# A change to a kernel

A Trainium2 kernel in raw Bass. Each change is traced through the code before it is run; then its result is given, and at the end why.

## The inputs

From the reference program:

~~~python
D_MODEL = 1024
BATCH = 1
SEQ = 2048
DEPTH = 2
DEC_BATCH = 8
DEC_SEQ = 8
PAST_LEN = 8192
PAGE_SIZE = 128
ATTN_HEADS = 8
KV_HEADS = 2
HEAD_DIM = 64
Q_PER_KV = ATTN_HEADS // KV_HEADS
ATTN_WIDTH = ATTN_HEADS * HEAD_DIM
KV_WIDTH = KV_HEADS * HEAD_DIM
WINDOW = 128
ROPE_THETA = 10000.0
HG_HEADS = 4
HG_DK = 128
HG_DV = 128
HG_KW = HG_HEADS * HG_DK
HG_VW = HG_HEADS * HG_DV
HG_CHUNK = 64
MIX_WIDTH = ATTN_WIDTH + HG_VW
IN_COLS = 2 * ATTN_WIDTH + 2 * KV_WIDTH + 2 * HG_KW + 2 * HG_VW
PLE_DIM = 256
DN_ALPHA = (2 * DEPTH) ** 0.25
DN_BETA = (8 * DEPTH) ** -0.25
NORM_EPS = 1e-5
NEG_INF = -1e30
kernel_name = 'hymba_swa_sink_hgrn2_deepnorm_decode_step'
_drawn_inputs = setup_inputs
def setup_inputs(seed: int = 0) -> dict:
    key = jax.random.key(seed)
    ks = jax.random.split(key, 20)
    cache_w = min(WINDOW, PAST_LEN)
    f32 = jnp.float32
    col_scale = jnp.concatenate([
        jnp.ones((ATTN_WIDTH + KV_WIDTH,), f32),
        jnp.full((KV_WIDTH,), DN_BETA, f32),
        jnp.ones((ATTN_WIDTH + 2 * HG_KW,), f32),
        jnp.full((HG_VW,), DN_BETA, f32),
        jnp.ones((HG_VW,), f32)])
    w_in = jax.random.normal(ks[7], (DEPTH, D_MODEL, IN_COLS), f32) * D_MODEL ** -0.5 * col_scale
    return {
        'x_prompt': jax.random.normal(ks[0], (BATCH, SEQ, D_MODEL), f32),
        'x_sample': jax.random.normal(ks[1], (DEC_BATCH, DEC_SEQ, D_MODEL), f32),
        'cache_k_win': jax.random.normal(ks[2], (DEPTH, DEC_BATCH, cache_w, KV_HEADS, HEAD_DIM), f32),
        'cache_v_win': jax.random.normal(ks[3], (DEPTH, DEC_BATCH, cache_w, KV_HEADS, HEAD_DIM), f32),
        'state_hgrn': 0.3 * jax.random.normal(ks[4], (DEPTH, DEC_BATCH, HG_HEADS, HG_DK, HG_DV), f32),
        'p_prompt': jax.random.normal(ks[5], (DEPTH, BATCH, SEQ, PLE_DIM), f32),
        'p_sample': jax.random.normal(ks[6], (DEPTH, DEC_BATCH, DEC_SEQ, PLE_DIM), f32),
        'w_in': w_in,
        'attn_sinks': 0.5 * jax.random.normal(ks[8], (DEPTH, ATTN_HEADS), f32),
        'attn_norm_g': 1.0 + 0.02 * jax.random.normal(ks[9], (DEPTH, ATTN_WIDTH), f32),
        'hg_lb_logits': 0.5 * jax.random.normal(ks[10], (DEPTH, HG_KW), f32),
        'hg_norm_g': 1.0 + 0.02 * jax.random.normal(ks[11], (DEPTH, HG_VW), f32),
        'w_out': jax.random.normal(ks[12], (DEPTH, MIX_WIDTH, D_MODEL), f32) * MIX_WIDTH ** -0.5 * DN_BETA,
        'ln_g': 1.0 + 0.02 * jax.random.normal(ks[13], (DEPTH, D_MODEL), f32),
        'ln_b': 0.02 * jax.random.normal(ks[14], (DEPTH, D_MODEL), f32),
        'w_ple_proj': jax.random.normal(ks[15], (DEPTH, PLE_DIM, D_MODEL), f32) * PLE_DIM ** -0.5,
        'w_ple_gate': jax.random.normal(ks[16], (DEPTH, D_MODEL, D_MODEL), f32) * D_MODEL ** -0.5,
    }
def setup_inputs(seed=0):
    import zlib
    import numpy as np
    out = dict(_drawn_inputs(seed))
    spreads = {}
    factors = {'attn_sinks': 8.0, 'attn_norm_g': 8.0, 'hg_norm_g': 8.0}
    for name, (base, spread) in spreads.items():
        noise = np.random.default_rng([zlib.crc32(name.encode()), seed]).standard_normal(out[name].shape)
        drawn = base * np.exp(spread * noise) if base else spread * noise
        out[name] = __import__('jax').numpy.asarray(drawn.astype(out[name].dtype))
    for name, factor in factors.items():
        out[name] = (out[name] * factor).astype(out[name].dtype)
    return out
~~~

## The kernel

This version passes the check below. Parts that the changes do not touch are left out, as marked.

~~~python
from contextlib import ExitStack
import numpy as np
import concourse.bass as bass
from concourse import mybir
F32 = mybir.dt.float32
F32R = mybir.dt.float32r
BF16 = mybir.dt.bfloat16
I32 = mybir.dt.int32
ALU = mybir.AluOpType
ACT = mybir.ActivationFunctionType
AX = mybir.AxisListType
P = 128
DEPTH = 2
D = 1024
KC = D // P
SEQ = 2048
DEC_BATCH, DEC_SEQ = 8, 8
DEC = DEC_BATCH * DEC_SEQ
NT = SEQ // P + 1
PAIRS = (NT - 1) // 2
# ... lines 21 to 26 left out
GH, DK = 4, 128
# ... lines 28 to 31 left out
PC = PLE // P
# ... lines 33 to 35 left out
SCALE = HD ** -0.5
TINY = 2.0 ** -60
LEVELS = (64, 32, 16, 8, 4, 2, 1)
NEAR = 32
# ... lines 40 to 47 stand in the diff
    level_mm level_prod level_sub level_took ln_in logf_done lsig_done m_high m_in m_split max_done
    late_done mix_ps mix_st0 mix_st1 ms_done nmax_done normed o_done pT_act pT_dve pT_ps p_high p_in
# ... lines 50 to 57 left out
    def __init__(self, sem, begun=0):
        self.sem, self.begun = sem, begun
    def at(self, value):
        return self.sem, value + self.begun
def following_phase(S, counts):
    return {n: Signal(signal.sem, signal.begun + counts.get(n, 0)) for n, signal in S.items()}
def wait(eng, signal, value):
    if not isinstance(value, int) or value > 0:
        eng.wait_ge(*signal.at(value))
# ... lines 67 to 81 left out
def counted(value, names):
    return {n: value for n in names.split()}
ATTENTION_COUNTS = {
    **counted(NT, "x_split x_high z_kv z_q z_g rope_mul rope_sum v_copied v_moved qkT_ps qkT_sb scores_done pv_done squared"),
    **counted(NT, "ms_done rstd_done scaled gate_done tanh_done gT_ps uT_out"),
    **counted(NT - 1, "attnT_done summed ssq_ps"),
# ... lines 88 to 94 stand in the diff
    **counted(NT, "x_split x_high z_q z_f z_g z_v zqf_sb qf_ps act_abs act_exp act_ln qT_sb lsig_done kx_done bounds_done gap_done"),
    **counted(NT, "gap_exp gap_ln logf_done sum_done sig_done gate_done k_exp v_copied khx_done ends_exp ends_prod near_done"),
# ... lines 97 to 109 stand in the diff
        self.chunks, self.arrived, self.counts, self.rows, self.gain = chunks, arrived, counts, rows, gain
        self.apart = apart
        if apart:
            self.sections = []
            with ExitStack() as space:
                for k, size in enumerate((apart, chunks - apart)):
                    shape = [P, size, cols]
                    with nc.sbuf_tensor(f"{name}_whole{k}", shape, F32) as whole:
# ... lines 118 to 123 left out
        with ExitStack() as space:
            self.low = space.enter_context(nc.sbuf_tensor(name + "_low", shape, F32R))
            self.high = space.enter_context(nc.sbuf_tensor(name + "_high", shape, F32R))
            self.beside = {n: space.enter_context(nc.sbuf_tensor(name + "_" + n, shape, dt)) for n, shape, dt in beside}
    def of(self, c):
        if not self.apart:
            return self.whole[:, c, :], self.low[:, c, :], self.high[:, c, :]
        section, c = (self.sections[0], c) if c < self.apart else (self.sections[1], c - self.apart)
        return [t[:, c, :] for t in section]
# ... lines 133 to 138 stand in the diff
    def round(self, act, S, layer, c):
        act.wait_ge(self.arrived[c], self.counts(c, layer))
        whole, _, high = self.of(c)
        act.activation(high, whole, ACT.Copy,
                       scale=1.0 if self.gain(c) is None else self.gain(c)).then_inc(S["w_high"].sem, 1)
    def remainder(self, eng, S, c):
        whole, low, high = self.of(c)
        high = high.bitcast(F32)
        split = S["w_split"].sem
        eng.wait_ge(*S["w_high"].at(c + 1))
        if self.gain(c) is None:
            eng.tensor_tensor(low, whole, high, ALU.subtract).then_inc(split, 1)
        else:
            eng.scalar_tensor_tensor(out=low, in0=whole, scalar=self.gain(c), in1=high, op0=ALU.mult,
                                     op1=ALU.subtract).then_inc(split, 1)
    def ready(self, pe, S, c):
        pe.wait_ge(*S["w_split"].at(c + 1))
# ... lines 156 to 166 left out
        self.layer, self.dram, self.S, self.weights = layer, dram, S, weights
# ... lines 168 to 172 left out
        S = self.S
        sp.dma_start(self.raw[n][:, :, :], self.dram["xT0" if self.layer == 0 else "xT1"][token_tile(n)])\
            .then_inc((S["x_in0"], S["x_in1"])[n].sem, 16)
    def split_high(self, act, n):
        S = self.S
        act.wait_ge(*(S["x_in0"], S["x_in1"])[n].at(16))
        if n == 0:
            for q in range(4):
                part = act.activation(quarter(self.xh[0][:, :, :], q), strided(self.raw[0][:, :, :], q), ACT.Copy)
        else:
            part = act.activation(self.xh[n][:, :, :], self.raw[n][:, :, :], ACT.Copy)
        part.then_inc(S["x_high"].sem, 1)
    def split_low(self, eng, n):
        S = self.S
# ... lines 187 to 195 left out
        S, w = self.S, self.weights
# ... lines 197 to 204 left out
        S, w = self.S, self.weights
# ... lines 206 to 210 left out
class OutputLead:
# ... lines 212 to 215 left out
            def sb(name, shape, dt=F32):
                return space.enter_context(nc.sbuf_tensor(f"o{layer}_" + name, shape, dt))
# ... lines 218 to 222 left out
            sb("between", [P, 24])
# ... lines 224 to 229 left out
        self.layer, self.dram, self.S, self.weights = layer, dram, S, weights
        raw1, high1, low1 = second
        self.raw, self.high, self.low = (self.mraw, raw1), (mh, high1), (ml, low1)
# ... lines 233 to 239 left out
        for to, name in ((self.ln_g, "ln_g"), (self.ln_b, "ln_b")):
            sp.dma_start(to[:, :], self.dram[name][self.layer].partition_broadcast(P)).then_inc(self.S["ln_in"].sem, 16)
    def split_high(self, act, n):
        act.wait_ge(*self.S["m_in"].at(16 * n + 16))
        wait(act, self.S["mix_ps"], n - 1)
        act.activation(self.high[n % 2][:, :, :], self.raw[n % 2][:, :, :], ACT.Copy).then_inc(self.S["m_high"].sem, 1)
# ... lines 246 to 249 left out
            .then_inc(self.S["m_split"].sem, 1)
# ... lines 251 to 257 left out
    def mix(self, pe, n, c):
# ... lines 259 to 265 stand in the diff
                                low[:, :, half], (c,), c == 0, c == KC - 1)
        if c == KC - 1:
            mm.then_inc(S["mix_ps"].sem, 1)
class AttentionLead:
    def __init__(self, layer, dram, S, weights):
        self.layer, self.dram, self.S, self.weights = layer, dram, S, weights
        self.xh, self.xl = weights.beside["xh0"], weights.beside["xl0"]
    def load(self, sp, first, last):
        self.weights.load(sp, self.dram, self.layer, first, last)
    def round(self, act, first, last):
        for c in range(first, last):
            self.weights.round(act, self.S, self.layer, c)
    def remainder(self, dve, first, last):
        for c in range(first, last):
            self.weights.remainder(dve, self.S, c)
    def split_high(self, act, turned):
        act.activation(self.xh[:, :, :].rearrange("p c t -> p (c t)"), turned[:, :], ACT.Copy).then_inc(self.S["x_high"].sem, 1)
    def split_low(self, dve, turned):
        dve.wait_ge(*self.S["x_high"].at(1))
# ... lines 285 to 291 stand in the diff
            return ctx.enter_context(nc.sbuf_tensor(f"a{layer}_" + name, shape, dt))
        def ps(name, cols):
            return ctx.enter_context(nc.psum_tensor(f"a{layer}_" + name, [P, cols], F32))
# ... lines 295 to 325 left out
        q_dec = qT[:, 0:2, :].rearrange("p a (b h t) -> p (a b) h t", h=4, t=DEC_SEQ)
# ... lines 327 to 334 stand in the diff
                sp.dma_start(xraw[k][:, :, :], dram["xT0" if layer == 0 else "xT1"][token_tile(n)])\
                        .then_inc((S["x_in0"], S["x_in1"])[k].sem, 16)
            def store_mix(j, k):
                n = 2 * j + k
                sp.wait_ge(*S["uT_out"].at(n + 1))
                for s in range(KV):
                    for e in range(2):
                        of, to = slice(HD * s, HD * s + HD), slice(HD * e, HD * e + HD)
# ... lines 343 to 349 left out
                sp.dma_start(to[:, :, :], table[:, :, :]).then_inc(S["tables_in"].sem, 16)
            for to, table in ((behind, dram["masks"][:, 1, 0:P]), (ahead, dram["masks"][:, 2, 0:P]),
                              (dec_rows, dram["masks"][:, 3, :])):
                sp.dma_start(to[:, :], table).then_inc(S["tables_in"].sem, 16)
# ... lines 354 to 365 left out
                sp.dma_start(vn[:, b, :], v[0][rows, :]).then_inc(S["vn_in"].sem, 16)
# ... lines 367 to 369 left out
            for c in range(4):
                for g in range(4):
                    b = 4 * (c % 2) + g
                    to = dram["regroup"][b * DEC_SEQ:(b + 1) * DEC_SEQ, (c // 2) * 256:(c // 2 + 1) * 256]
# ... lines 374 to 378 left out
# ... lines 379 to 389 stand in the diff
# ... lines 390 to 401 left out
# ... lines 402 to 407 stand in the diff
# ... lines 408 to 450 left out
        def _(act):
            def split_high(j, k):
                n = 2 * j + k
                act.wait_ge(*(S["x_in0"], S["x_in1"])[k].at(16 * j + 16))
                wait(act, S["z_g"], n - 1)
                act.activation(xh[k][:, :, :], xraw[k][:, :, :], ACT.Copy).then_inc(S["x_high"].sem, 1)
# ... lines 457 to 486 left out
            def exps(j, k):
                n = 2 * j + k
                for s in range(KV):
# ... lines 490 to 492 left out
                    for h in range(4 * s, 4 * s + 4):
                        act.activation(probs[:, h, :], scores[:, h, own], ACT.Exp, bias=nmax[:, h:h + 1],
                                       scale=SCALE, accum_out=rowsum[:, h:h + 1])
# ... lines 496 to 504 left out
            if layer == 0:
# ... lines 506 to 508 left out
                for c in range(KC):
                    weights.round(act, S, layer, c)
            split_high(0, 1)
# ... lines 512 to 521 stand in the diff
            act.activation(kcT[:, :, :], SC[:, 1024:2048], ACT.Copy).then_inc(S["kcT_sb"].sem, 1)
# ... lines 523 to 552 left out
            rest(j, 0)
# ... lines 554 to 562 stand in the diff
            rest(PAIRS - 1, 1)
# ... lines 564 to 574 left out
        def _(dve):
# ... lines 576 to 662 left out
            def gated(j, k):
# ... lines 664 to 667 left out
                dve.tensor_tensor(mixT[k][:, :, :].rearrange("p j t -> p (j t)"),
                                  attnT[:, :, :].rearrange("p j t -> p (j t)"), T[:, :], ALU.mult)\
# ... lines 670 to 675 stand in the diff
                dve.wait_ge(*prior["yT_st"].at(16 * NT))
            dve.tensor_scalar(nsink[:, :], C["sinks"][:, layer, :], -1.0, None, ALU.mult).then_inc(S["sink_done"].sem, 1)
# ... lines 678 to 690 left out
                                     op0=ALU.is_ge, op1=ALU.add).then_inc(S["masks_done"].sem, 1)
            dve.wait_ge(*S["masks_done"].at(1))
            dve.tensor_scalar(sides[:, 1, :], sides[:, 0, :], -1.0, 1.0, ALU.mult, ALU.add).then_inc(S["masks_done"].sem, 1)
# ... lines 694 to 715 left out
            dve.tensor_scalar(ms[:, :], ssq[:, :], 4.0 / AW, 4.0 * EPS, ALU.mult, ALU.add).then_inc(S["ms_done"].sem, 1)
            dve.wait_ge(*S["rstd_done"].at(1))
            dve.scalar_tensor_tensor(out=u[:, :], in0=attn[:, :], scalar=rstd[:, 0:1], in1=gate[0][:, :],
# ... lines 719 to 739 stand in the diff
# ... lines 740 to 906 left out
            def step(j, k):
                transpose_qk(j, k)
                z_kv(j + k, 1 - k)
                sum_squares(j - 1 + k, 1 - k)
                score(j, k)
                z_q(j + k, 1 - k)
                transpose_gate(j - 1 + k, 1 - k)
                z_g(j + k, 1 - k, 0)
                transpose_probs(j, k)
                z_g(j + k, 1 - k, 1)
                values(j, k)
# ... lines 918 to 951 left out
def recurrence_phase(nc, block, layer, C, dram, S, weights, following, first_part, lead, given, prior):
    wh, wl = weights.high, weights.low
    with ExitStack() as ctx:
        def sb(name, shape, dt=F32):
            return ctx.enter_context(nc.sbuf_tensor(f"r{layer}_" + name, shape, dt))
# ... lines 957 to 1001 left out
        def _(sp):
# ... lines 1003 to 1016 left out
            def store_state(b, k):
# ... lines 1018 to 1024 stand in the diff
            sp.wait_ge(*prior["mix_st0"].at(64 * (PAIRS + 1)))
            sp.wait_ge(*prior["mix_st1"].at(64 * PAIRS))
# ... lines 1027 to 1044 left out
                store_mix(n)
# ... lines 1046 to 1075 stand in the diff
                pool.wait_ge(*S["x_high"].at(n + 1))
                wait(pool, S["z_v"], n - 1)
                pool.tensor_tensor(xl[k][:, :, :], xraw[:, :, :], xh[k][:, :, :].bitcast(F32),
                                   ALU.subtract).then_inc(S["x_split"].sem, 1)
# ... lines 1080 to 1143 left out
        def _(act):
            def split_high(n, k):
                wait(act, S["x_in0"], 16 * n)
                wait(act, S["z_v"], n - 1)
                act.activation(xh[k][:, :, :], xraw[:, :, :], ACT.Copy).then_inc(S["x_high"].sem, 1)
# ... lines 1149 to 1177 left out
            def middle(n, levels, after=lambda l: None):
                for l, h in enumerate(levels):
                    act.wait_ge(*S["level_sub"].at(passed(n) + l + 1))
                    act.activation(E[l % 2][:, :], E[l % 2][:, :], ACT.Exp).then_inc(S["level_exp"].sem, 1)
                    if l == 5:
                        copy_uT(n - 1)
                    after(l)
                act.wait_ge(*S["khx_done"].at(n + 1))
                wait(act, S["o_done"], n)
                if first(n):
                    for j in range(2):
                        act.activation(dec_s[:, :, 4 * j:4 * j + 4], G[:, :, DEC_SEQ * j + DEC_SEQ - 1::32], ACT.Exp)
                else:
                    wait(act, S["state_done"], n)
                    act.activation(decay[:, :], G[:, :, P - 1], ACT.Exp)
                act.activation(kh[:, :, :], kh[:, :, :], ACT.Exp)
                act.activation(qG[:, :, :], G[:, :, :], ACT.Exp).then_inc(S["ends_exp"].sem, 1)
# ... lines 1195 to 1240 left out
            def step(n, k, last=False):
# ... lines 1242 to 1261 stand in the diff
            step(1, 1)
            step(2, 0)
            with act.Fori(2, PAIRS) as j:
                step(2 * j - 1, 1)
# ... lines 1266 to 1276 stand in the diff
            copy_khT(n)
            squares(n)
# ... lines 1279 to 1285 stand in the diff
                dve.scalar_tensor_tensor(out=lsig[:, :, :].rearrange("p a c -> p (a c)"), in0=FG[:, :], scalar=0.0,
                                         in1=expo[:, :, :].rearrange("p a c -> p (a c)"), op0=ALU.min,
                                         op1=ALU.subtract).then_inc(S["lsig_done"].sem, 1)
# ... lines 1289 to 1298 left out
                    dve.tensor_scalar(expo[:, 0, c], lsig[:, 0, c], C["log_rest"][:, g:g + 1], C["log_lb"][:, g:g + 1],
                                      ALU.add, ALU.min)
                    op = dve.tensor_scalar(expo[:, 1, c], lsig[:, 0, c], C["log_rest"][:, g:g + 1],
                                           C["log_lb"][:, g:g + 1], ALU.add, ALU.max)
# ... lines 1303 to 1309 stand in the diff
                wait(dve, S["ends_exp"], n)
# ... lines 1311 to 1342 left out
            def take_near(n, levels):
                dve.wait_ge(*S["level_took"].at(passed(n) + len(levels)))
# ... lines 1345 to 1351 stand in the diff
                    sample_rows(sample)
                NLEV = len(levels)
# ... lines 1354 to 1371 left out
                if first(n):
                    g8 = flat(G).rearrange("p (b t) -> p b t", t=DEC_SEQ)
                    dve.tensor_tensor(flat(kh).rearrange("p (b t) -> p b t", t=DEC_SEQ),
                                      g8[:, :, DEC_SEQ - 1:DEC_SEQ].to_broadcast([P, GW // DEC_SEQ, DEC_SEQ]), g8,
                                      ALU.subtract).then_inc(S["khx_done"].sem, 1)
                else:
                    wait(dve, S["khT_ps"], n)
# ... lines 1379 to 1386 stand in the diff
# ... lines 1387 to 1414 left out
            dve.tensor_copy(C["log_rest"][:, :], C["log_bounds"][:, layer, 1, :])
# ... lines 1416 to 1418 left out
            for g in range(GH):
                scan = dve.tensor_tensor_scan(G[:, g, :], resets[:, :, :].rearrange("p b t -> p (b t)"),
                                              lsig[:, 0, g * P:(g + 1) * P], 0.0, ALU.mult, ALU.add)
# ... lines 1422 to 1428 stand in the diff
            def step(n, k, sample=None):
                middle(n, k, LEVELS, sample=sample)
                front(n + 1, 1 - k)
# ... lines 1432 to 1435 left out
            with dve.Fori(6, PAIRS) as j:
# ... lines 1437 to 1451 stand in the diff
        def _(pe):
# ... lines 1453 to 1629 left out
            mm.then_inc(S["low_read"].sem, 1)
# ... lines 1631 to 1649 left out
# ... lines 1650 to 1676 stand in the diff
# ... lines 1677 to 1679 left out
def output_phase(nc, block, layer, C, dram, S, weights, lead, first_part, prior):
    more = layer < DEPTH - 1
    with ExitStack() as ctx:
        def ps(name):
            return ctx.enter_context(nc.psum_tensor(f"o{layer}_" + name, [P, D], F32))
        first = first_part
# ... lines 1686 to 1690 left out
        MX, HT, GT, PL = first_part.MX, first_part.HT, ps("GT"), ps("PL")
# ... lines 1692 to 1713 left out
            def step(n, k):
                load_row(n + 2)
                load_p(n + 2)
                store_y(n, k)
                load_m(n + 3)
                if not (isinstance(n, int) and n == 0):
                    store_yT(n - 1)
# ... lines 1721 to 1749 left out
                    .then_inc(S["m_split"].sem, 1)
# ... lines 1751 to 1771 left out
            def step(n, k):
                if not (isinstance(n, int) and n == 0):
                    split_m(n + 2, k)
                root(n + 1)
                affine(n + 1, 1 - k)
                split_p(n + 1)
# ... lines 1778 to 1787 left out
        def _(act):
# ... lines 1789 to 1791 left out
                act.activation(mh[k][:, :, :], mraw[:, :, :], ACT.Copy).then_inc(S["m_high"].sem, 1)
# ... lines 1793 to 1800 left out
            def gate_tanh(n):
                act.wait_ge(*S["gate_ps"].at(n + 1))
                wait(act, S["y_done"], n)
                act.activation(th[:, :], GT[:, :], ACT.Tanh, scale=0.5).then_inc(S["tanh_done"].sem, 1)
            def copy_yT(n):
                if not more:
                    return
# ... lines 1808 to 1818 stand in the diff
                    split_m(*split)
                if not (isinstance(n, int) and n == 0):
                    copy_yT(n - 1)
                gate_tanh(n)
                split_p(n + 1)
# ... lines 1824 to 1851 left out
        def _(dve):
# ... lines 1853 to 1877 left out
            def embed(n, k):
                dve.wait_ge(*S["tanh_done"].at(n + 1))
                dve.wait_ge(*S["ple_ps"].at(n + 1))
                dve.scalar_tensor_tensor(out=th[:, :], in0=th[:, :], scalar=1.0, in1=PL[:, :], op0=ALU.add,
                                         op1=ALU.mult).then_inc(S["blend"].sem, 1)
                dve.wait_ge(*S["blend"].at(n + 1))
                dve.scalar_tensor_tensor(out=hb[k][:, :], in0=th[:, :], scalar=0.5, in1=hb[k][:, :],
                                         op0=ALU.mult, op1=ALU.add).then_inc(S["y_done"].sem, 1)
# ... lines 1886 to 1896 stand in the diff
                norm(n + 1, 1 - k)
                embed(n, k)
# ... lines 1899 to 1913 left out
        def _(pe):
# ... lines 1915 to 1924 left out
            def mix(n, half, k):
                if half == 0:
                    pe.wait_ge(*S["m_high"].at(n + 1))
                    pe.wait_ge(*S["m_split"].at(n + 1))
                    wait(pe, S["h_sum"], 1 if isinstance(n, int) and n == 2 else n)
                mm = product((MX, halves[half]), mh[k], ml[k], mixing, KC)
                if half == 1:
                    mm.then_inc(S["mix_ps"].sem, 1)
# ... lines 1933 to 1964 left out
                t.then_inc(S["yT_ps"].sem, 1)
            def step(n, k, mixes=True):
                if mixes:
                    mix(n + 1, 0, 1 - k)
                turn_h(n, k)
                if mixes:
                    mix(n + 1, 1, 1 - k)
                if not (isinstance(n, int) and n == 0):
                    turn_y(n - 1, 1 - k)
                gate(n)
                ple(n)
# ... lines 1976 to 1978 left out
            product((MX, halves[1]), mh[0], ml[0], mixing, KC, 4, KC).then_inc(S["mix_ps"].sem, 1)
# ... lines 1980 to 1991 stand in the diff
# ... lines 1992 to 1999 left out
class Constants:
    def __init__(self, C, dram, S, sb):
        self.C, self.dram, self.S = C, dram, S
        self.logits, self.top, self.e = sb("logits", [P, DEPTH, GH]), sb("c_top", [P, GH]), sb("c_e", [P, DEPTH, GH])
        self.total, self.inverse, self.lb = sb("total", [P, GH]), sb("inverse", [P, GH]), sb("lb", [P, GH])
        self.rest, self.first = sb("rest", [P, GH]), sb("first", [P, GH])
        self.bounds, self.none = sb("bounds", [P, DEPTH, 2, GH]), sb("none", [P, DEPTH, GH])
        self.done = 0
    def load(self, act):
        C, dram, S = self.C, self.dram, self.S
        act.dma_start(C["ident"][:, :], dram["ident"][:, :]).then_inc(S["const_in"].sem, 16)
        act.dma_start(C["sinks"][:, :, :], dram["sinks"][:, :, :]).then_inc(S["const_in"].sem, 16)
        act.dma_start(self.logits[:, :, :], dram["logits"][:, :, :]).then_inc(S["const_in"].sem, 16)
    def load_masks(self, sp):
        C, dram, S = self.C, self.dram, self.S
# ... lines 2015 to 2020 left out
                .then_inc(S["gains_in"].sem, 16)
# ... lines 2022 to 2027 left out
        C = self.C
# ... lines 2029 to 2041 left out
        e, total, first, lb, rest = self.e, self.total, self.first, self.lb, self.rest
# ... lines 2043 to 2060 left out
    def excluded(self, dve):
        dve.wait_ge(*self.S["const_exp"].at(2))
        for i in range(DEPTH):
            to = self.C["log_bounds"][:, i, 0, :]
            self.op(dve, dve.tensor_tensor(to, to, self.none[:, i, :], ALU.add))
def program(nc, dram):
    with ExitStack() as ctx:
        def sb(name, shape, dt=F32):
            return ctx.enter_context(nc.sbuf_tensor(name, shape, dt))
        S = semaphores(nc, ctx, SEMAPHORES)
        C = dict(
            ident=sb("ident", [P, P]), identb=sb("identb", [P, P], BF16), diagonal=sb("diagonal", [P, NEAR], I32),
# ... lines 2073 to 2083 stand in the diff
            return dram["w_gate"][layer, c - KC] if c < 2 * KC else dram["w_proj"][layer, c - 2 * KC]
# ... lines 2085 to 2101 stand in the diff
        S_out = S
        with nc.Block() as block:
            for layer in range(DEPTH):
                S_rec = following_phase(S, ATTENTION_COUNTS)
                prior, S_out = S_out, following_phase(S_rec, RECURRENCE_COUNTS)
                S_next = following_phase(S_out, {**OUTPUT_COUNTS, "x_in0": -16})
# ... lines 2108 to 2114 stand in the diff
def shape_constants():
# ... lines 2116 to 2130 left out
    levels = np.zeros((P, len(LEVELS), P // 2), np.int32)
# ... lines 2132 to 2140 left out
        lead, cols = prompt.shape[:-2], prompt.shape[-1]
# ... lines 2142 to 2159 left out
        gains=np.concatenate([attn_norm_g, hg_norm_g], 1).reshape(DEPTH, KC, P).swapaxes(1, 2),
# ... lines 2161 to 2186 left out
~~~

## The check

Each version is built for the chip and then run in the instruction-level simulator with its race detector on. The run must end, and the outputs must be finite and agree with the reference within bounds. A version can fail by a data race, a semaphore race, a deadlock, NaN or inf, wrong values, a read of memory that it has not written, or a refusal by the build. The simulator fills memory that was never written with NaN and refuses most reads of bytes that still belong to an earlier tile. The race detector takes semaphore waits and drains, with what follows from them, as order. Queue order serves between TensorE's matmuls and transposes, except in the row-tile case below; on another engine it does not order a compute instruction's write after an earlier compute instruction's read, whatever the distance. It also counts as data races, when nothing orders them, two engines on one PSUM bank and 32-partition quadrant, reads included; two matmuls from different row tiles of one tiling mode into one bank and quadrant; and two Pool instructions in which different Q7 cores both read or both write the same 16 partitions, the cores being counted from each operand's start partition. A wait on an engine's compute instruction covers its earlier compute instructions. Most reads of SBUF or PSUM bytes last written under another tensor's name are refused, padding included.

## Change 1, to the kernel above

~~~diff
--- before.py
+++ after.py
@@ -40,8 +40,9 @@
 NEAR_LEVELS = (16, 8, 4, 2, 1)
 DEC_LEVELS = (4, 2, 1)
 UPDATES = 3
+PARTS = 2 * KC + PC
 SEMAPHORES = """
-    dec_sum passed low_read masks_done
+    dec_sum passed low_read masks_done part_in part_st
     A_done act_abs act_exp act_ln blend bounds_done kc_in centred const_dve const_exp const_in
     den_done diag_ps ends_exp ends_prod exp_done gains_in gap_done gap_exp gap_ln gate_done gate_ps
     hT_ps h_done h_high h_low h_sum k_exp kcT_ps kcT_sb khT_ps khT_sb khx_done kx_done level_exp
@@ -88,7 +89,7 @@
     **counted(KV * NT, "max_done nmax_done sinkd_done exp_done den_done rden_done pT_ps"),
     **counted(KV * (NT - 1), "folded divided unfolded"),
     **counted(1, "normed pT_act pT_dve pnT_sb kcT_ps kcT_sb zeroed sink_done"),
-    **counted(KC, "w_high w_split"), "masks_done": 2, "tables_in": 6 * 16, "kc_in": 16, "vn_in": 16 * (1 + DEC_BATCH),
+    "w_high": KC + PARTS, "w_split": KC + PARTS, "part_in": 16 * PARTS, "part_st": 32 * PARTS, "gains_in": 16, "masks_done": 2, "tables_in": 6 * 16, "kc_in": 16, "vn_in": 16 * (1 + DEC_BATCH),
     "win_st": 16 * (2 + 2 * DEC_BATCH + 2), "regrouped": 16 * 17, "mix_st0": 64 * (PAIRS + 1), "mix_st1": 64 * PAIRS,
     "x_in0": 16 * (PAIRS + 1), "x_in1": 16 * PAIRS}
 RECURRENCE_COUNTS = {
@@ -97,13 +98,13 @@
     **counted(NT, "A_done khT_ps khT_sb diag_ps o_done update_ps squared ms_done rstd_done normed u_done uT_ps uT_out state_done"),
     **counted(len(LEVELS) * (NT - 1) + len(DEC_LEVELS), "level_sub level_exp level_prod level_mm level_took"),
     **counted(DEC_BATCH, "rows_done sd_mm sd_done sd_read"), **counted(1, "dec_sum late_done low_read"), "zeroed": 3,
-    **counted(96, "sd_in0 sd_in1"), **counted(32, "sd_in2 sd_in3"), "sd_st0": 80, "sd_st1": 64, "gains_in": 16, "mix_st2": 16 * NT,
+    **counted(96, "sd_in0 sd_in1"), **counted(32, "sd_in2 sd_in3"), "sd_st0": 80, "sd_st1": 64, "mix_st2": 16 * NT,
     "x_in0": 16 * (NT - 1), "x_in1": 16, "w_high": KC, "w_split": KC}
 OUTPUT_COUNTS = {
     **counted(NT, "m_high m_split mix_ps p_high p_split h_sum stats_done var_done ve_done rstd_done centred scaled h_done hT_ps"),
     **counted(NT, "h_high h_low gate_ps tanh_done ple_ps blend y_done"),
     **counted(16 * NT, "m_in row_in p_in"), "ln_in": 32, "y_st0": 16 * (PAIRS + 1), "y_st1": 16 * PAIRS,
-    **counted(2 * KC + PC, "w_high w_split"), **counted(NT, "yT_ps yT_sb"), "yT_st": 16 * NT}
+    **counted(NT, "yT_ps yT_sb"), "yT_st": 16 * NT}
 class Weights:
     def __init__(self, nc, name, chunks, cols, arrived, counts, rows, gain=lambda c: None, beside=(), apart=0):
         shape = [P, chunks, cols]
@@ -133,6 +134,16 @@
     def parts(self, first, last):
         (_, low, high), start = (self.sections[0], 0) if last <= self.apart else (self.sections[1], self.apart)
         return high[:, first - start:last - start, :], low[:, first - start:last - start, :]
+    def load_part(self, sp, dram, layer, c, part):
+        _, low, high = self.of(c)
+        to = (high, low)[part]
+        sp.dma_start(to.bitcast(F32), dram["w_parts"][layer, part, c]).then_inc(self.arrived[c], 16)
+    def load_parts(self, sp, dram, layer, first, last):
+        for c in range(first, last):
+            for part in range(2):
+                self.load_part(sp, dram, layer, c, part)
+    def arrived_parts(self, pe, layer, c):
+        pe.wait_ge(self.arrived[c], self.counts(c, layer))
     def load(self, sp, dram, layer, first, last):
         for c in range(first, last):
             sp.dma_start(self.of(c)[0], self.rows(dram, layer, c)).then_inc(self.arrived[c], 16)
@@ -259,7 +270,7 @@
         S, w = self.S, self.weights
         pe.wait_ge(*S["m_high"].at(n + 1))
         pe.wait_ge(*S["m_split"].at(n + 1))
-        w.ready(pe, S, c)
+        w.arrived_parts(pe, self.layer, c)
         high, low = w.parts(0, KC)
         for half in (slice(0, 512), slice(512, 1024)):
             mm = split_products(pe, (self.MX, self.HT)[n][:, half], self.high[n], self.low[n], high[:, :, half],
@@ -285,7 +296,7 @@
         dve.tensor_tensor(self.xl[:, :, :].rearrange("p c t -> p (c t)"), turned[:, :],
                           self.xh[:, :, :].bitcast(F32).rearrange("p c t -> p (c t)"), ALU.subtract)\
             .then_inc(self.S["x_split"].sem, 1)
-def attention_phase(nc, block, layer, C, dram, S, weights, following, lead, given, prior):
+def attention_phase(nc, block, layer, C, dram, S, weights, following, lead, given, prior, parts):
     wh, wl = weights.high, weights.low
     with ExitStack() as ctx:
         def sb(name, shape, dt=F32):
@@ -327,8 +338,17 @@
         probs_dec = probs[:, :, :].rearrange("p (c s) t -> p c (s t)", s=2)
         pT_dec = pT[:, 0, 0:4, :]
         own, before = slice(P, 2 * P), slice(0, P)
+        part, part_high, part_low = (weights.beside[n] for n in ("part", "part_high", "part_low"))
         @block.sync
         def _(sp):
+            def load_part(c):
+                sp.dma_start(part[:, :], parts(dram, layer, c)).then_inc(S["part_in"].sem, 16)
+            def exchange_part(c):
+                sp.wait_ge(*S["w_split"].at(KC + c + 1))
+                for i, of in enumerate((part_high, part_low)):
+                    sp.dma_start(dram["w_parts"][layer, i, c], of[:, :].bitcast(F32)).then_inc(S["part_st"].sem, 16)
+                if c + 1 < PARTS:
+                    load_part(c + 1)
             def load_x(j, k):
                 n = 2 * j + k
                 wait(sp, S["x_split"], n - 1)
@@ -379,11 +399,16 @@
             sp.wait_ge(*S["uT_out"].at(1))
             for c in range(4):
                 sp.dma_start(dram["mixT"][NT - 1, :, c, :], mixT[0][:, c, :]).then_inc(S["mix_st0"].sem, 16)
-            with sp.Fori(1, PAIRS - 1) as j:
+            sp.dma_start(C["gains"][:, 0:KC, 0], dram["gains"][layer]).then_inc(S["gains_in"].sem, 16)
+            load_part(0)
+            for j in range(1, PAIRS - 1):
                 load_x(j + 1, 1)
+                exchange_part(3 * (j - 1))
                 store_mix(j - 1, 1)
                 load_x(j + 2, 0)
+                exchange_part(3 * (j - 1) + 1)
                 store_mix(j, 0)
+                exchange_part(3 * (j - 1) + 2)
             sp.wait_ge(*S["x_split"].at(NT))
             lead.load_x(sp, 0)
             store_mix(PAIRS - 2, 1)
@@ -402,6 +427,7 @@
             sp.wait_ge(*S["win_st"].at(16 * (2 + 2 * DEC_BATCH + 2)))
             sp.wait_ge(*S["mix_st0"].at(64 * (PAIRS + 1)))
             sp.wait_ge(*S["mix_st1"].at(64 * PAIRS))
+            sp.wait_ge(*S["part_st"].at(32 * PARTS))
         @block.gpsimd
         def _(pool):
             def split_low(j, k):
@@ -512,10 +538,17 @@
             gate_tanh(0, 0)
             copy_v(0, 0)
             move_v(0, 0)
-            def rest(j, k):
+            def high_part(c):
+                act.wait_ge(*S["gains_in"].at(16))
+                act.wait_ge(*S["part_in"].at(16 * c + 16))
+                wait(act, S["part_st"], 32 * c)
+                act.activation(part_high[:, :], part[:, :], ACT.Copy, scale=C["gains"][:, c, :]).then_inc(S["w_high"].sem, 1)
+            def rest(j, k, c=None):
                 exps(j, k)
                 copy_v(j + k, 1 - k)
                 gate_tanh(j + k, 1 - k)
+                if c is not None:
+                    high_part(c)
                 copy_attnT(j, k)
                 move_v(j + k, 1 - k)
             act.wait_ge(*S["kcT_ps"].at(1))
@@ -554,9 +587,11 @@
             with act.Fori(2, PAIRS) as j:
                 copy_qkT(j - 1, 1)
                 split_high(j, 1)
-                rest(j - 1, 1)
+                high_part(3 * j - 6)
+                rest(j - 1, 1, 3 * j - 5)
                 copy_qkT(j, 0)
                 split_high(j + 1, 0)
+                high_part(3 * j - 4)
                 rest(j, 0)
             copy_qkT(PAIRS - 1, 1)
             lead.split_high(act, 0)
@@ -670,6 +705,7 @@
                     .then_inc(S["uT_out"].sem, 1)
             if layer == 0:
                 given.prepare(dve)
+                dve.memset(C["gains"][:, KC:, :], 1.0)
             else:
                 dve.wait_ge(*prior["y_st0"].at(16 * (PAIRS + 1)))
                 dve.wait_ge(*prior["y_st1"].at(16 * PAIRS))
@@ -719,21 +755,30 @@
                                      op0=ALU.mult, op1=ALU.mult).then_inc(S["scaled"].sem, 1)
             unfold(0, 1)
             gates(1, 0)
-            def step(j, k):
+            def low_part(c):
+                dve.wait_ge(*S["w_high"].at(KC + c + 1))
+                dve.scalar_tensor_tensor(out=part_low[:, :], in0=part[:, :], scalar=C["gains"][:, c, :],
+                                         in1=part_high[:, :].bitcast(F32), op0=ALU.mult, op1=ALU.subtract)\
+                    .then_inc(S["w_split"].sem, 1)
+            def step(j, k, *chunks):
                 sum_squares(j - 1 + k, 1 - k)
                 row_max(j, k)
                 scale_gate(j - 1 + k, 1 - k)
+                for c in chunks[0:1]:
+                    low_part(c)
                 divide(j, k)
                 rope(j + k, 1 - k)
                 gated(j - 1 + k, 1 - k)
                 unfold(j, k)
                 gates(j + k, 1 - k)
+                for c in chunks[1:2]:
+                    low_part(c)
             step(1, 0)
-            step(1, 1)
-            step(2, 0)
+            step(1, 1, 0, 1)
+            step(2, 0, 2)
             with dve.Fori(3, PAIRS) as j:
-                step(j - 1, 1)
-                step(j, 0)
+                step(j - 1, 1, 3 * j - 6, 3 * j - 5)
+                step(j, 0, 3 * j - 4)
             step(PAIRS - 1, 1)
             sum_squares(PAIRS - 1, 1)
             following.remainder(dve, lead.S, 0)
@@ -1018,7 +1063,6 @@
                 sp.wait_ge(*S["sd_done"].at(b + 1))
                 sp.dma_start(dram["ss"][layer, b].rearrange("h k v -> k h v"), s_dec[k][:, :, :])\
                     .then_inc(sd_st[k].sem, 16)
-            sp.dma_start(C["gains"][:, :], dram["gains"][layer]).then_inc(S["gains_in"].sem, 16)
             for b in range(4):
                 load_state(b)
             load_x(2)
@@ -1046,30 +1090,36 @@
             sp.wait_ge(*S["x_split"].at(NT))
             for k in range(2):
                 sp.wait_ge(*sd_st[k].at(64))
-            sp.wait_ge(*S["gains_in"].at(16))
+            sp.wait_ge(*S["gains_in"].at(0))
             sp.wait_ge(*S["mix_st2"].at(16 * (NT - 3)))
             lead.load_m(sp, 0)
             sp.wait_ge(*S["z_v"].at(NT - 1))
             sp.wait_ge(*lead.S["m_in"].at(16))
             lead.load_m(sp, 1)
             sp.wait_ge(*S["low_read"].at(1))
-            following.load(sp, dram, layer, 0, KC)
+            following.load_parts(sp, dram, layer, 0, KC)
             store_mix(NT - 3)
             sp.wait_ge(*S["z_v"].at(NT))
-            following.load(sp, dram, layer, KC, KC + 2)
+            following.load_parts(sp, dram, layer, KC, KC + 2)
             sp.wait_ge(*S["qf_ps"].at(NT))
             sp.wait_ge(*S["sum_done"].at(NT))
             lead.load_row(sp)
             lead.load_p(sp)
             sp.wait_ge(*lead.S["m_split"].at(1))
             sp.dma_start(lead.mraw[:, :, :], lead.dram["mixT"][2]).then_inc(lead.S["m_in"].sem, 16)
-            following.load(sp, dram, layer, KC + 2, following.chunks)
+            following.load_parts(sp, dram, layer, KC + 2, 2 * KC - 1)
+            following.load_part(sp, dram, layer, 2 * KC - 1, 1)
+            following.load_parts(sp, dram, layer, 2 * KC, 2 * KC + 1)
+            following.load_part(sp, dram, layer, 2 * KC + 1, 1)
             store_mix(NT - 2)
             sp.wait_ge(*S["gate_done"].at(NT))
             lead.load_norm(sp)
             sp.wait_ge(*S["state_done"].at(NT))
             sp.dma_start(dram["sp"][layer].rearrange("h k v -> k h v"), state[:, :, :]).then_inc(sd_st[0].sem, 16)
             store_mix(NT - 1)
+            sp.wait_ge(*lead.S["mix_ps"].at(2))
+            following.load_part(sp, dram, layer, 2 * KC - 1, 0)
+            following.load_part(sp, dram, layer, 2 * KC + 1, 0)
         @block.gpsimd
         def _(pool):
             def split_low(n, k):
@@ -1242,20 +1292,16 @@
                 def after(l):
                     if l == 1 and last:
                         lead.split_high(act, 0)
+                    elif l == 3 and last:
+                        lead.split_high(act, 1)
                     elif l == 1:
                         split_high(n + 2, k)
                     if l == 5:
                         copy_z(n + 1)
-                        if last:
-                            following.round(act, lead.S, layer, 0)
-                            following.round(act, lead.S, layer, 1)
                 middle(n, LEVELS, after)
                 front_log(n + 1)
                 gather(n)
                 copy_khT(n)
-                if last:
-                    following.round(act, lead.S, layer, 2)
-                    lead.split_high(act, 1)
                 front_exp(n + 1)
                 squares(n)
                 copy_v(n + 1)
@@ -1266,11 +1312,7 @@
                 step(2 * j, 0)
             n = NT - 1
             step(n - 1, 1, True)
-            following.round(act, lead.S, layer, 3)
-            def rounds(l):
-                if l < 4:
-                    following.round(act, lead.S, layer, l + 4)
-            middle(n, LEVELS, rounds)
+            middle(n, LEVELS)
             lead.split_p_high(act)
             lead.split_high(act, 2)
             gather(n)
@@ -1279,7 +1321,7 @@
             copy_uT(n)
         @block.vector
         def _(dve):
-            def front(n, k, between=lambda: None):
+            def front(n, k):
                 dve.wait_ge(*S["act_ln"].at(n + 1))
                 wait(dve, S["kx_done"], n)
                 wait(dve, S["gate_done"], n)
@@ -1303,7 +1345,6 @@
                 op.then_inc(S["bounds_done"].sem, 1)
                 dve.wait_ge(*S["bounds_done"].at(n + 1))
                 dve.tensor_tensor(expo[:, 0, :], expo[:, 0, :], expo[:, 1, :], ALU.subtract).then_inc(S["gap_done"].sem, 1)
-                between()
                 dve.wait_ge(*S["gap_ln"].at(n + 1))
                 dve.tensor_tensor(lsig[:, 0, :], expo[:, 1, :], expo[:, 0, :], ALU.add).then_inc(S["logf_done"].sem, 1)
                 dve.wait_ge(*S["logf_done"].at(n + 1))
@@ -1345,7 +1386,7 @@
                 wait_apart(dve, S["passed"], S["diag_ps"], n + 1)
                 dve.copy_predicated(near[:, :, :], C["diagonal"][:, :].unsqueeze(1).to_broadcast([P, GH, NEAR]),
                                     M[:, 0:GH * NEAR].rearrange("p (g t) -> p g t", g=GH)).then_inc(S["near_done"].sem, 1)
-            def middle(n, k, levels, after=lambda l: None, sample=None, taken_two=lambda: None):
+            def middle(n, k, levels, after=lambda l: None, sample=None):
                 second = isinstance(n, int) and n == 1
                 dve.wait_ge(*S["sum_done"].at(n + 1))
                 if sample is not None:
@@ -1379,8 +1420,6 @@
                     dve.tensor_tensor(kh[:, :, :], G[:, :, P - 1:P].to_broadcast([P, GH, P]), G[:, :, :],
                                       ALU.subtract).then_inc(S["khx_done"].sem, 1)
                 for l in range(NLEV - 3 if NLEV > 3 else 0, NLEV):
-                    if l == NLEV - 1:
-                        taken_two()
                     take_level(n, l, levels[l], min(l // 2 * 2 + 2, NLEV))
                 take_near(n, levels)
             def new_state(n):
@@ -1422,7 +1461,7 @@
             scan.then_inc(S["dec_sum"].sem, 1)
             dve.wait_ge(*S["dec_sum"].at(1))
             dve.wait_ge(*S["zeroed"].at(2))
-            dve.wait_ge(*S["gains_in"].at(16))
+            dve.wait_ge(*S["gains_in"].at(0))
             middle(0, 0, DEC_LEVELS)
             dve.sem_inc(S["state_done"].sem, 1)
             front(1, 1)
@@ -1437,15 +1476,8 @@
                 step(2 * j - 1, 1)
                 step(2 * j, 0)
             n = NT - 1
-            def first_two():
-                following.remainder(dve, lead.S, 0)
-                following.remainder(dve, lead.S, 1)
-            middle(n - 1, 1, LEVELS, taken_two=first_two)
-            front(n, 0, lambda: following.remainder(dve, lead.S, 2))
-            def remainders(l):
-                if l < 5:
-                    following.remainder(dve, lead.S, l + 3)
-            middle(n, 0, LEVELS, remainders)
+            step(n - 1, 1)
+            middle(n, 0, LEVELS)
             new_state(n)
             gated(n, 0)
         @block.tensor
@@ -1650,27 +1682,24 @@
             output_and_update(n - 1)
             pe.wait_ge(*S["qT_sb"].at(NT))
             pe.wait_ge(*S["kx_done"].at(NT))
-            for c in range(4):
+            for c in range(6):
                 lead.mix(pe, 0, c)
             level(n, 0, LEVELS[0])
             level(n, 1, LEVELS[1])
             transpose_u(n - 1)
-            lead.mix(pe, 0, 4)
-            lead.mix(pe, 0, 5)
+            lead.mix(pe, 0, 6)
+            lead.mix(pe, 0, 7)
             level(n, 2, LEVELS[2])
             level(n, 3, LEVELS[3])
-            lead.mix(pe, 0, 6)
-            lead.mix(pe, 0, 7)
+            for c in range(3):
+                lead.mix(pe, 1, c)
             pe.wait_ge(*S["gate_done"].at(NT))
             pe.wait_ge(*S["v_copied"].at(NT))
             level(n, 4, LEVELS[4])
             level(n, 5, LEVELS[5])
-            lead.mix(pe, 1, 0)
-            lead.mix(pe, 1, 1)
+            lead.mix(pe, 1, 3)
             level(n, 6, LEVELS[6])
             diagonal(n)
-            lead.mix(pe, 1, 2)
-            lead.mix(pe, 1, 3)
             transpose_kh(n)
             lead.mix(pe, 1, 4)
             output_and_update(n)
@@ -1808,11 +1837,7 @@
                 act.wait_ge(*S["yT_ps"].at(n + 1))
                 wait(act, S["yT_st"], 16 * n)
                 act.activation(yT[:, :, :], HT[:, :], ACT.Copy).then_inc(S["yT_sb"].sem, 1)
-            for c in range(KC, KC + 6):
-                weights.round(act, S, layer, c)
             high_h(0)
-            for c in range(KC + 6, weights.chunks):
-                weights.round(act, S, layer, c)
             def step(n, split=None):
                 high_h(n)
                 if split is not None:
@@ -1886,11 +1911,7 @@
             add_row(0, 0)
             norm(0, 0)
             add_row(1, 1, HT)
-            for c in range(KC, KC + 4):
-                weights.remainder(dve, S, c)
             low_h(0)
-            for c in range(KC + 4, weights.chunks):
-                weights.remainder(dve, S, c)
             def step(n, k):
                 low_h(n)
                 add_row(n + 1, 1 - k)
@@ -1980,12 +2001,13 @@
             pe.wait_ge(*S["h_high"].at(1))
             pe.wait_ge(*S["h_low"].at(1))
             for c in range(KC):
-                pe.wait_ge(*S["w_split"].at(KC + c + 1))
+                weights.arrived_parts(pe, layer, KC + c)
                 for half in halves:
                     mm = split_products(pe, GT[:, half], hh, hl, gating[0][:, :, half], gating[1][:, :, half], (c,),
                                         c == 0, c == KC - 1)
             mm.then_inc(S["gate_ps"].sem, 1)
-            pe.wait_ge(*S["w_split"].at(weights.chunks))
+            for c in range(2 * KC, weights.chunks):
+                weights.arrived_parts(pe, layer, c)
             ple(0)
             step(1, 1, False)
             with pe.Fori(1, PAIRS) as j:
@@ -2073,11 +2095,12 @@
             near=sb("near", [P, len(NEAR_LEVELS), NEAR // 2], I32), batch_rows=sb("batch_rows", [P, DEC_BATCH]),
             sinks=sb("sinks", [P, DEPTH, HEADS + 4]), neg_half=sb("neg_half", [P, GH]),
             log_bounds=sb("log_bounds", [P, DEPTH, 2, GH]), log_lb=sb("log_lb", [P, GH]),
-            log_rest=sb("log_rest", [P, GH]), gains=sb("gains", [P, KC]))
+            log_rest=sb("log_rest", [P, GH]), gains=sb("gains", [P, PARTS, 1]))
         given = Constants(C, dram, S, sb)
+        dram = {**dram, "w_parts": nc.dram_tensor("dram_w_parts", (DEPTH, 2, PARTS, P, D), F32, kind="Internal").ap()}
         arrived = [ctx.enter_context(nc.semaphore(f"w_arrived{c}")) for c in range(2 * KC + PC)]
         def count(phase):
-            return lambda c, layer: (layer * 48 + 16 * phase) if c < KC else (layer * 16 + 16)
+            return lambda c, layer: (layer * 64 + (16, 32, 64)[phase - 1]) if c < KC else (layer * 32 + 32)
         def output_rows(dram, layer, c):
             if c < KC:
                 return dram["w_out"][layer, c]
@@ -2085,17 +2108,18 @@
         x_parts = [(f"{n}{k}", [P, KC, P], F32R) for n in ("xh", "xl") for k in range(2)]
         x_whole = [(f"xraw{k}", [P, KC, P], F32) for k in range(2)]
         p_tiles = [("probs", [P, HEADS, P], F32), ("pT", [P, 2, HEADS, P], F32)]
+        part_tiles = [("part", [P, D], F32), ("part_high", [P, D], F32R), ("part_low", [P, D], F32R)]
         caches = [(n, [P, DEC_BATCH, KVW], F32) for n in ("kc", "vc", "kcT")]
         attention = Weights(nc, "w_attn", KC, A_COLS, arrived, count(1),
                             lambda dram, layer, c: dram["w_in"][layer, c, :, 0:A_COLS],
-                            beside=x_parts + x_whole + caches + p_tiles)
+                            beside=x_parts + x_whole + caches + p_tiles + part_tiles)
         recurrence = Weights(nc, "w_rec", KC, R_COLS, arrived, count(2),
                              lambda dram, layer, c: dram["w_in"][layer, c, :, A_COLS:A_COLS + R_COLS], beside=x_parts)
         with ExitStack() as space:
             space.enter_context(nc.sbuf_tensor("w_rec_and_xh", [P, 2 * KC * R_COLS + 2 * KC * P], F32))
             raw = [space.enter_context(nc.sbuf_tensor(f"w_rec_raw{k}", [P, KC, P], F32)) for k in range(2)]
         output = Weights(nc, "w_out", 2 * KC + PC, D, arrived, count(3), output_rows,
-                         lambda c: C["gains"][:, c:c + 1] if c < KC else None, apart=KC)
+                         apart=KC)
         second = (raw[1], recurrence.beside["xh1"], recurrence.beside["xl1"])
         sb("weights_space", [P, 2 * (2 * KC + PC) * D])
         S = following_phase(S, {"gains_in": 12 * 16})
@@ -2108,7 +2132,7 @@
                 lead_rec = RecurrenceLead(nc, layer, dram, S_rec, recurrence, [raw[1], raw[1]])
                 lead_out = OutputLead(nc, layer, dram, S_out, output, second)
                 lead_attn = AttentionLead(layer + 1, dram, S_next, attention)
-                attention_phase(nc, block, layer, C, dram, S, attention, recurrence, lead_rec, given, prior)
+                attention_phase(nc, block, layer, C, dram, S, attention, recurrence, lead_rec, given, prior, output_rows)
                 recurrence_phase(nc, block, layer, C, dram, S_rec, recurrence, output, lead_rec, lead_out, given, S)
                 output_phase(nc, block, layer, C, dram, S_out, output, lead_attn, lead_out, S_rec)
                 S = S_next
~~~

### Trace

1. The hunks in order:
 - Constants: `PARTS` = 16+2 = 18; new semaphores `part_in` and `part_st`.
 - Attention counts: `w_high`/`w_split` become 26, `part_in` 288, `part_st` 576, `gains_in` 16. The `gains_in` entry leaves the recurrence counts, and `w_high`/`w_split` leave the output counts.
 - `Weights`: `load_part`, `load_parts` and `arrived_parts`, DMAs from `w_parts` into high and low. `mix` waits on arrival.
 - Attention SP: `load_part`/`exchange_part`, a Python loop, the gains load, and a final `part_st` wait.
 - Attention Act and DVE: `high_part`, `low_part`, and a memset of gains 8..17.
 - Recurrence: raw loads become part loads, rounds and remainders go, `gains_in` waits use `at(0)`, and the PE mix order moves.
 - Output: rounds and remainders go; PE waits on `arrived`.
 - Program: gains `[P,18,1]`, internal DRAM `w_parts`, new arrival counts, and three 4096-byte tiles beside the attention weights.

2. Chunk indices. NT = 17 and PAIRS = 8. SP runs j=1..6 with chunks 3(j-1)..3(j-1)+2: 0,1,2 first, 9,10,11 at j=4, and 15,16,17 last. Act runs j=2..7 with 3j-6, 3j-5, 3j-4: the same 0..17. DVE gives 0,1 in `step(1, 1, 0, 1)`, 2 in `step(2, 0, 2)`, then j=3..7 gives 3..17. All agree.

3. Can the first trips deadlock? SP issues `load_part(0)`, then at j=1 `load_x(2,1)`, which Act's `split_high(2,1)` needs (`x_in1` 48). Act runs `high_part(0)` with `part_in` 16 before `exps(1,1)`. DVE runs `low_part(0)` after `scale_gate(1,0)`, SP sees `w_split` 9 and loads part 1, and `high_part(1)` sees `part_in` 32. SP then issues `load_x(3,0)` before blocking in `exchange_part(1)`, so `split_high(3,0)` with `x_in0` 64 is served. `low_part(1)` ends `step(1,1)`, and `high_part(2)` follows. Every printed edge points backward. In the last trip `load_x(8,0)` precedes `exchange_part(16)`, which serves `split_high(8,0)`, `x_in0` 144. The engine that computes rstd is in a left-out line.

4. Reuse within the exchange. `part` is reloaded only after `w_split` KC+c+1, which follows both readers. `part_high` is rewritten after `part_st` 32c. `part_low` is rewritten after `w_high`, which follows that wait. The two stores of a chunk share `part_st`, but only full totals are awaited. Closed for c = 0..17 against each other.

5. Gains. The begun value is 192 in layer 0, `at(16)` is 208, and recurrence's `at(0)` is 192+16 = 208. The totals agree. The memset of columns 8..17 reaches Act through `low_part`, then `w_split`, then `part_in`. `C["gains"][:, c, :]` is `[P,1]`, a legal scale and scalar. The place of `load_masks` is left out.

6. Arrival counts in the first KC chunks: attention 16, recurrence 32, then two DMAs to 64; layer 1 adds 64. Later chunks get 32 per layer. `count` gives exactly these. `w_parts` is read after SP's `part_st` 576, so DRAM is ordered.

7. Space of attention, in bytes per partition:
 - A_COLS = 3328-2048 = 1280; low and high take 2·8·1280·4 = 81920, assuming the raw weight shares low's bytes, as the later names suggest.
 - `x_parts` 16384 gives 98304. `x_whole` 8192 gives 106496. Caches 12288 give 118784. `probs` 4096 and `pT` 8192 give 131072.
 - The new tiles are `part` 131072–135168, `part_high` 135168–139264, and `part_low` 139264–143360.
 `weights_space` is 2·18·1024·4 = 147456, so they fit.

8. What else lives there? Recurrence's low and high take 2·8·2048·4 = 131072. Then come `xh0` 131072–135168, `xh1` 135168–139264, `xl0` 139264–143360, and `xl1` 143360–147456. `w_rec_and_xh` ends at 139264, so raw0 lies on `xl0` and raw1 on `xl1`. The output section agrees: chunk 15's high falls on `xh1` and chunk 17's on raw1, exactly the two loads delayed to `mix_ps` 2. Before the change attention ended at 131072, so the lead's x tiles lay on free bytes. Now `part` lies under `xh0`, `part_high` under `xh1`, and `part_low` under `xl0`.

9. Is `part` safe from `lead.split_high(act, 0)`, which writes `xh0`? The last reader is `low_part(17)` in `step(7, 0, ...)`, ahead of `rope(7,1)`. Act's `copy_qkT(7,1)` needs the transpose of that rope before `lead.split_high`. Ordered; no further part load is issued.

10. Are `part_high` and `part_low` safe? Their last readers are the DMAs of `exchange_part(17)`, completing on `part_st` at 576. The waits on `part_st` are Act's `wait(act, S["part_st"], 32 * c)`, at most 544, and SP's `sp.wait_ge(*S["part_st"].at(32 * PARTS))`, at the very end of attention's SP stream. After issuing the stores, SP waits only for `x_split` NT and issues `lead.load_x(sp, 0)`. Act splits it, and `split_low` of tile 0 writes `xl0`, the bytes of `part_low`. The chain is `x_in0`, `x_high`, `split_low`; it never passes 576. Tile 1's high write into `xh1` meets `part_high` likewise.

11. Could queue order save it? The lead's x load follows the stores on SP, but its completion says nothing of theirs: the Trainium skill's DMA page states that completion is not FIFO per issuing engine. The final SP wait orders later SP work only, and all phases share one `nc.Block()`, so no printed barrier orders Act, DVE or Pool behind it. The call sites of `split_low` are left out, but they are unchanged and cannot wait on the new semaphore. Recurrence's printed SP lines first matter for tile 2, so tile 0's split does not depend on them. The suspicion stands.

12. Remaining places. The delayed high loads of chunks 15 and 17 follow `mix_ps` 2, so the last reads of `xh1` and raw1's bytes are over. PE waits on `arrived` for all gating and ple chunks. For the `mix` order, c = 0..7 for tile 0 and 0..4 for tile 1 stay ascending. The removed Act and DVE rounds take only their own waits along. DMA into an F32R tile through `bitcast(F32)` keeps the tensor name and the rounded bits.

13. Weighing: the indices, counts and DRAM traffic hold. The fault is the overlay: chunk 17's stores still read `part_high` and `part_low` while the recurrence lead writes `xh1` and `xl0` over the same bytes. A race detector working from semaphore waits should report it whatever the timing. The residual doubt is the left-out allocation lines and whether the detector credits SP's DMA order. A data race is forecast.

Verdict before the run: it fails with a data race (chance of passing: 23 in 100).

### Result

The version passed the check. It also gave the right result on a Trainium2 chip.

## Why change 1 passed

A near version failed with a data race:

~~~text
RaceCondition: Single-core race (core 0)
WRITE(w_out_high1) without proper synchronization with prior op READ(w_rec_xh1) which is Pool instruction #368, but this WRITE is only synchronized with Pool instructions through #367. The current op is SDMA packets on HWDGE queue of SP (qSPDynamicHW) engines 0,1,2,3,4,5,6,7,8,9,10,11,12,13,14,15 (#312 on engine 0).
Prior Instruction I-3194 :  PL TensorTensor wait:S[m_high]>=2 out=[dt.float32r@w_rec_xl1_set:[[1024, 128], [1, 1024]]] in=[dt.float32@w_rec_raw1_set:[[1024, 128], [1, 1024]], dt.float32@w_rec_xh1_set:[[1024, 128], [1, 1024]]] op=AluOpType.subtract  update:S[m_split]++1
[cut]
~~~

From that version to this one:

~~~diff
--- before.py
+++ after.py
@@ -135,9 +135,12 @@
         (_, low, high), start = (self.sections[0], 0) if last <= self.apart else (self.sections[1], self.apart)
         return high[:, first - start:last - start, :], low[:, first - start:last - start, :]
+    def load_part(self, sp, dram, layer, c, part):
+        _, low, high = self.of(c)
+        to = (high, low)[part]
+        sp.dma_start(to.bitcast(F32), dram["w_parts"][layer, part, c]).then_inc(self.arrived[c], 16)
     def load_parts(self, sp, dram, layer, first, last):
         for c in range(first, last):
-            _, low, high = self.of(c)
-            for to, part in ((high, 0), (low, 1)):
-                sp.dma_start(to.bitcast(F32), dram["w_parts"][layer, part, c]).then_inc(self.arrived[c], 16)
+            for part in range(2):
+                self.load_part(sp, dram, layer, c, part)
     def arrived_parts(self, pe, layer, c):
         pe.wait_ge(self.arrived[c], self.counts(c, layer))
@@ -1105,5 +1108,8 @@
             sp.wait_ge(*lead.S["m_split"].at(1))
             sp.dma_start(lead.mraw[:, :, :], lead.dram["mixT"][2]).then_inc(lead.S["m_in"].sem, 16)
-            following.load_parts(sp, dram, layer, KC + 2, following.chunks)
+            following.load_parts(sp, dram, layer, KC + 2, 2 * KC - 1)
+            following.load_part(sp, dram, layer, 2 * KC - 1, 1)
+            following.load_parts(sp, dram, layer, 2 * KC, 2 * KC + 1)
+            following.load_part(sp, dram, layer, 2 * KC + 1, 1)
             store_mix(NT - 2)
             sp.wait_ge(*S["gate_done"].at(NT))
@@ -1112,4 +1118,7 @@
             sp.dma_start(dram["sp"][layer].rearrange("h k v -> k h v"), state[:, :, :]).then_inc(sd_st[0].sem, 16)
             store_mix(NT - 1)
+            sp.wait_ge(*lead.S["mix_ps"].at(2))
+            following.load_part(sp, dram, layer, 2 * KC - 1, 0)
+            following.load_part(sp, dram, layer, 2 * KC + 1, 0)
         @block.gpsimd
         def _(pool):
~~~

The easiest break is the delayed part loads into the second output section. Its low halves start at byte 65536 and its high halves at 106496. Chunk 15's high therefore fills 135168–139264, the bytes of `xh1`, and chunk 17's fills 143360–147456, the bytes of `xl1` and raw1. The output lead uses these for its second tile.

The line that keeps it right is `sp.wait_ge(*lead.S["mix_ps"].at(2))`, placed before the two `load_part(..., 0)` calls. `mix` for tile 1 waits on `m_split` 2, and `mix_ps` 2 comes after its last product. Pool's subtract and TensorE's reads are both finished by then.

The near version loaded `KC + 2` to `following.chunks` at once, after only `m_split` 1. Its message names that pair: the write of `w_out_high1` against Pool I-3194, which reads `w_rec_xh1` and raw1 under `m_high` 2. Chunk 17 over raw1 and `xl1` was likely the next report (not run).

The new wait closes no cycle: tile 1's mix needs only chunks 0 to 7, loaded earlier. The message and the code settle the case.

The trace in hindsight. Step 11 went wrong, and steps 10 and 13 built on it. It said the lead's x load has a completion that "says nothing of theirs". That took the Trainium skill's warning, whose example is a later k = 1 DMA, as if it covered equal spreads. The part stores and `lead.load_x(sp, 0)` both span 128 partitions on SP's queue, so both have k = 16.

The same DMA page says that when a later descriptor completes, an earlier one in that queue of the engine has finished reading, and only reads of `part_high` and `part_low` were at stake. The check itself states only that a wait on an engine's compute instruction covers its earlier compute instructions.

`act.wait_ge(*(S["x_in0"], S["x_in1"])[n].at(16))` thus likely orders the stores' reads before the write of `xh0`, and through `x_high` before that of `xl0`. For `xh1` the `x_in1` wait does the same. Steps 8 and 12 placed and closed the two delayed loads correctly.

To carry over. When a compute write reuses bytes that an earlier DMA only reads, check whether a waited later DMA on the same queue covers all the same SDMA engines before calling it a race. When weights are loaded over a lead's operands, check that the wait follows the last reader of each tile, not of the first only.
